# A change to a kernel

A Trainium2 kernel in Tile. Each change is traced through the code before it is run; then its result is given, and at the end why.

## The inputs

From the reference program:

~~~python
D_MODEL = 1024
BATCH = 1
SEQ = 256
DEPTH = 1
MLA_HEADS = 8
MLA_Q_LORA = 384
MLA_KV_LORA = 256
MLA_DN = 64
MLA_DR = 32
MLA_DV = 64
ROPE_THETA = 10000.0
Q_BLOCK = 128
SSM_HEADS = 16
SSM_HEAD_DIM = 64
SSM_D_INNER = SSM_HEADS * SSM_HEAD_DIM
SSM_GROUPS = 4
SSM_STATE = 64
SSM_CONV = 5
SSM_CHUNK = 128
SSM_CONV_DIM = SSM_D_INNER + 2 * SSM_GROUPS * SSM_STATE
CNV_CH = 512
CNV_WIDTH = 31
N_EXPERTS = 32
TOP_K = 4
D_FF = 1024
SWIGLU_LIMIT = 7.0
SWIGLU_ALPHA = 1.702
MOE_BLOCK = 128
DN_ALPHA = (2 * DEPTH) ** 0.25
DN_BETA = (8 * DEPTH) ** -0.25
IN_SIZES = (MLA_Q_LORA, MLA_KV_LORA, MLA_DR,
            SSM_D_INNER, SSM_CONV_DIM, 2 * SSM_HEADS,
            CNV_CH, CNV_CH,
            3 * D_MODEL)
N_IN = sum(IN_SIZES)
kernel_name = "hybrid_mla_ssd_conformer_moe_deepnorm"
~~~

The reference program's inputs, by name, type and shape:

~~~text
x: float32 [1, 256, 1024]
w_in: float32 [1, 1024, 7360]
b_in: float32 [1, 7360]
mla_q_norm: float32 [1, 384]
mla_kv_norm: float32 [1, 256]
mla_w_uq: float32 [1, 384, 768]
mla_w_ukv: float32 [1, 256, 1024]
w_br_attn: float32 [1, 512, 1024]
ssm_conv_w: float32 [1, 5, 1536]
ssm_conv_b: float32 [1, 1536]
ssm_dt_bias: float32 [1, 2, 16]
ssm_a_log: float32 [1, 2, 16]
ssm_d: float32 [1, 16]
ssm_norm: float32 [1, 1024]
w_br_ssm: float32 [1, 1024, 1024]
cnv_dw_w: float32 [1, 31, 512]
cnv_dw_b: float32 [1, 512]
cnv_ln_g: float32 [1, 512]
cnv_ln_b: float32 [1, 512]
w_br_conv: float32 [1, 512, 1024]
b_br_conv: float32 [1, 1024]
w_out: float32 [1, 1024, 1024]
ln1_g: float32 [1, 1024]
ln1_b: float32 [1, 1024]
router_w: float32 [1, 1024, 32]
router_b: float32 [1, 32]
moe_w_gate_up: float32 [1, 32, 1024, 2048]
moe_b_gate_up: float32 [1, 32, 2048]
moe_w_down: float32 [1, 32, 1024, 1024]
moe_b_down: float32 [1, 32, 1024]
ln2_g: float32 [1, 1024]
ln2_b: float32 [1, 1024]
~~~

## The kernel

This version passes the check below. Parts that the changes do not touch are left out, as marked.

~~~python
from contextlib import ExitStack
import numpy as np
import concourse.bass as bass
import concourse.tile as tile
from concourse import mybir
from concourse._compat import with_exitstack
F32 = mybir.dt.float32
F32R = mybir.dt.float32r
I32 = mybir.dt.int32
U32 = mybir.dt.uint32
AF = mybir.ActivationFunctionType
ALU = mybir.AluOpType
AX = mybir.AxisListType
PSUM = bass.MemoryType.PSUM
P = 128
D = 1024
S = 256
KT = D // P
HEADS = 8
DN, DR, DV = 64, 32, 64
QL, KVL = 384, 256
G = 4
NE = 32
FF = 1024
CAP = 64
TINY = 32
TOP = CAP + TINY
SL = 2 * TOP
LIMIT = 7.0
SIG_ALPHA = 1.702
DN_ALPHA = 2.0 ** 0.25
RSQRT_SEED = float(0x5F3759DF)
SCALE = (DN + DR) ** -0.5
UB = 8
NAHEAD = 4
NR = (11, 12, 14, 18, 19)
SLOTS = (9, 10, *range(9), *range(11, NR[4]))
XK = 2
LOW_POOL = tuple(u for u in range(3, 82) if u % 3 or u > 60 and u % 2)
MANUAL = {mybir.EngineType.PE}
OFF = dict(cq=0, ckv=384, kr=640, z=672, xbc=1696, dt=3232, a=3264, g=3776,
           ga=4288, gs=5312, gc=6336)
def _swap(c):
    return np.concatenate([c[16:32], c[0:16]])
SEQ = """
# ... lines 46 to 54 left out
ORDER = [(w.rstrip("0123456789"), int(w[len(w.rstrip("0123456789")):])) for w in SEQ.split()]
N_MIX = ORDER.index(("end", 0))
# ... lines 57 to 59 left out
    def proj(off):
        cols = off + r(P) if np.isscalar(off) else off
        for kt in range(KT):
            blocks.append(("w_in", kt * P, cols))
# ... lines 64 to 108 left out
BLOCKS, B_MIX = _plan()
NU = -(-len(BLOCKS) // UB)
VEC = {}
def _vec_plan():
    n = 0
    for name, w in (("b_g", 4), ("b_z", 8), ("b_gc", 8), ("b_ga", 8), ("b_gs", 8), ("cw5", 60), ("cb5", 12),
                    ("cw31", 128), ("clg", 4), ("clb", 4),
                    ("b_a", 4), ("b_xbc", 12), ("b_cq", 3), ("b_ckv", 2), ("b_kr", 1), ("cb31", 4),
                    ("qn", 3), ("kvn", 2), ("sn", 8), ("sd", 8), ("bbc", 8), ("lng", 8), ("lnb", 8)):
        VEC[name] = (n, w)
        n += w
    return n
NV = _vec_plan()
CST = {}
# ... lines 123 to 125 left out
    def add(name, a, part=0):
        a = np.asarray(a, np.float32)
        CST[name] = (part, n[part], a.shape[1])
        n[part] += a.shape[1]
        cols[part].append(a)
# ... lines 131 to 139 left out
    pos = np.arange(S, dtype=np.float32)
# ... lines 141 to 148 left out
    slot = np.stack([p % CAP, p % TINY, p % TINY + CAP, p + TOP, p + TOP + P], 1) + 1
# ... lines 150 to 153 left out
def tile_trunk(ctx, tc, xT_d, xn_d, wf_d, vec_d, row_d, rw_d, cst_d, cst2_d, rope_d, ln1_d, ln2_d,
               bgu_d, bdn_d, wgu_d, wdn_d, out_d):
    nc = tc.nc
    V, A, T, PO = nc.vector, nc.scalar, nc.tensor, nc.gpsimd
    p0 = ctx.enter_context(tc.tile_pool(name="p0", bufs=1))
    psums = ExitStack()
    psp = psums.enter_context(tc.tile_pool(name="psp", bufs=1, space=PSUM))
    def mm(name, shape=None):
        return psp.tile(shape or [P, 512], F32, tag="mm", name=name, bufs=4)
    def sm(name, shape=None):
        return psp.tile(shape or [P, 512], F32, tag="sm", name=name, bufs=4)
    cst = [p0.tile(list(CONSTS.shape), F32, name="cst"), None]
    def C(name, a=0, b=None):
        i, o, w = CST[name]
        return cst[i][:, o + a:o + (w if b is None else b)]
    def W(name, i):
        o, _ = VEC[name]
        return vec[:, o + i:o + i + 1]
    def WR(name):
        o, w = VEC[name]
        return vec[:, o:o + w]
    rings = {}
    def slot(n, name, shape, dt=F32):
        return rings[n].tile(shape, dt, tag=f"r{n}", name=name, bufs=1)
    def open_ring(name, lo, hi):
        pool = ctx.enter_context(tc.tile_pool(name=name, bufs=1, side="right", reuse_waits="tile"))
        rings.update({n: pool for n in range(lo, hi)})
    open_ring("ring", 0, NR[0])
    wps, frs, xhs, mix, early = [ExitStack() for _ in range(5)]
    wp = wps.enter_context(tc.tile_pool(name="wp", bufs=1))
    fr = frs.enter_context(tc.tile_pool(name="fr", bufs=1))
    fx = xhs.enter_context(tc.tile_pool(name="fx", bufs=1))
    m1 = mix.enter_context(tc.tile_pool(name="m1", bufs=1, side="right"))
    m0 = early.enter_context(tc.tile_pool(name="m0", bufs=1, side="right"))
    vec = wp.tile([P, NV], F32, name="vec")
    xraw = slot(0, "xraw", [P, KT, S])
    xh = fx.tile([P, KT, S], F32R, name="xh")
    xl = fx.tile([P, KT, S], F32R, name="xl")
    last = {}
# ... lines 193 to 195 left out
    def unit(u):
        if u not in units:
            raw = wp.tile([P, UB, P], F32, tag="raw", name=f"raw{u}", bufs=3)
            last["sp"] = nc.sync.dma_start(raw, wf_d[u].rearrange("p (b n) -> p b n", n=P))
            h = wp.tile([P, UB, P], F32R, tag="wh", name=f"wh{u}", bufs=3)
            l = wp.tile([P, UB, P], F32R, tag="wl", name=f"wl{u}", bufs=3)
# ... lines 202 to 212 left out
    def nxt(n=1):
        b = state["b"]
        state["b"] = b + n
        h, l = unit(b // UB)
        i = b % UB
        assert i + n <= UB
        if n == 1:
            return h[:, i], l[:, i]
        return (h[:, i:i + n].rearrange("p b n -> p (b n)"),
                l[:, i:i + n].rearrange("p b n -> p (b n)"))
# ... lines 223 to 230 left out
    cst[1] = m1.tile(list(CONSTS2.shape), F32, name="cst2")
    row = wp.tile([P, 3 * NE], F32, name="row")
    nc.sync.dma_start(row, row_d)
    def ln_tiles(pool, name):
        return [(pool.tile([P, 5], F32, name=f"{name}mv{c}"), pool.tile([P, 2, 6], F32, name=f"{name}st{c}"))
                for c in range(2)]
# ... lines 237 to 240 left out
    def acc3(ps, nk, mh, ml):
        for k in range(nk):
            wh, wl = nxt()
            T.matmul(ps, wh, mh(k), start=(k == 0), stop=False)
            T.matmul(ps, wh, ml(k), start=False, stop=False)
            T.matmul(ps, wl, mh(k), start=False, stop=(k == nk - 1))
    def rsqrt(r, v, t):
        V.tensor_scalar(r.bitcast(I32), v.bitcast(I32), -0.5, RSQRT_SEED, op0=ALU.mult, op1=ALU.add)
        for _ in range(3):
            V.tensor_mul(t, r, v)
            V.scalar_tensor_tensor(t, t, -0.5, r, op0=ALU.mult, op1=ALU.mult)
            V.scalar_tensor_tensor(r, t, 1.5, r, op0=ALU.add, op1=ALU.mult)
    def proj(name):
        ps = mm(name, [P, S])
        acc3(ps, KT, lambda k: xh[:, k], lambda k: xl[:, k])
        return ps
    def split(dst_h, dst_l, src):
        A.copy(dst_h, src)
        last["dve"] = V.tensor_sub(dst_l, src, dst_h.bitcast(F32))
    nh = sum(VEC["clb"])
    V.tensor_scalar_mul(vec[:, 0:nh], vec[:, 0:nh], 0.5)
    cvh = fr.tile([P, 4, S], F32R, name="cvh")
    cvl = fr.tile([P, 4, S], F32R, name="cvl")
    ssh = fr.tile([P, 8, S], F32R, name="ssh")
    ssl = fr.tile([P, 8, S], F32R, name="ssl")
    oth = fr.tile([P, 4, S], F32R, name="oth")
    otl = fr.tile([P, 4, S], F32R, name="otl")
    def tmp(name, shape=None, tag="t1", bufs=4, dt=F32, pool=None):
        return (pool or m1).tile(shape or [P, S], dt, tag=tag, name=name, bufs=bufs)
    UW, RW = S + 31, S + 28
# ... lines 271 to 279 left out
    xps = [m0.tile([P, S + 4], F32, name=f"xp{c}") for c in range(3)]
# ... lines 281 to 289 left out
    cq = m0.tile([P, 5, S], F32, name="cq")
    cqh = m0.tile([P, 5, S], F32R, name="cqh")
    cql = m0.tile([P, 5, S], F32R, name="cql")
    nc.sync.dma_start(tab, rope_d)
    dtv = m1.tile([P, 2, NE], F32, name="dtv")
    av = m1.tile([P, 2, NE], F32, name="av")
    rr = m1.tile([P, 2, NE], F32, name="rr")
    csT = m1.tile([64, S], F32R, name="csT")
    selr = m1.tile([P, NE], F32R, name="selr")
    def colsum(name, t):
        ps = sm(name, [P, 2])
        for c in range(2):
            T.matmul(ps[:, c:c + 1], t[:, c * P:(c + 1) * P], C("ones", 0, 1), start=True, stop=True)
        return ps
    def fold(name, src):
        t = tmp(name)
        V.tensor_reduce(t, src.rearrange("p c n -> p n c"), axis=AX.X, op=ALU.add)
        return t
    def spread(name, col):
        ps = sm(name, [P, S])
        for c in range(2):
            T.matmul(ps[:, c * P:(c + 1) * P], col[:, c:c + 1].to_broadcast([P, P]), C("ident"),
                     start=True, stop=True)
        return ps
    def rstd(name, ps, n, eps):
        w = m1.tile([P, 3, 2], F32, tag="rst", name=name + "w", bufs=4)
        V.tensor_scalar(w[:, 0], ps, 1.0 / n, eps, op0=ALU.mult, op1=ALU.add)
        rsqrt(w[:, 1], w[:, 0], w[:, 2])
        return w[:, 1]
    def do_cnv(c):
        pa = proj(f"pa{c}")
        at = tmp(f"cav{c}")
        A.activation(at, pa, AF.Identity, bias=W("b_a", c), scale=1.0)
# ... lines 323 to 325 left out
        A.activation(th, pg, AF.Tanh, bias=W("b_g", c), scale=0.5)
# ... lines 327 to 338 left out
        py = sm(f"cvy{c}", [P, S])
# ... lines 340 to 349 left out
        acc = tmp(f"xacc{t}", tag="xacc", bufs=3, pool=m0)
# ... lines 351 to 355 left out
        dst = xs[:, t] if t < 8 else bmat[:, t - 8] if t < 10 else cmat[:, t - 10]
        V.scalar_tensor_tensor(dst, th, 1.0, acc, op0=ALU.add, op1=ALU.mult)
    def do_dt(_):
        sc = m0
# ... lines 360 to 363 left out
        dtr = sc.tile([P, 2, NE], F32, name="dtr")
        V.tensor_tensor(dtr, pdt, dtb.unsqueeze(1).to_broadcast([P, 2, NE]), op=ALU.add)
        ee = sc.tile([P, 2, NE], F32, name="ee")
        A.activation(ee, dtr, AF.Abs)
        A.activation(ee, ee, AF.Exp, scale=-1.0)
        sv = sc.tile([P, 2, NE], F32, name="sv")
# ... lines 370 to 372 left out
        zz = sc.tile([P, 2, NE], F32, name="zz")
        V.tensor_mul(zz, sv, sv)
        qq = sc.tile([P, 2, NE], F32, name="qq")
# ... lines 376 to 378 left out
        V.scalar_tensor_tensor(qq, qq, 1.0, sv, op0=ALU.add, op1=ALU.mult)
        V.tensor_scalar(dtr, dtr, 0.0, 0.5, op0=ALU.max, op1=ALU.mult)
        V.tensor_add(dtv, dtr, qq)
        V.tensor_scalar_mul(dtv, dtv, 2.0)
        na = sc.tile([P, NE], F32, name="na")
# ... lines 384 to 389 left out
        for c in range(2):
# ... lines 391 to 397 left out
            r2 = sc.tile([P, 2, NE], F32, name=f"r2{c}")
# ... lines 399 to 407 left out
    def do_cq(t):
        pc = proj(f"pc{t}")
        A.activation(cq[:, t], pc, AF.Identity, bias=W("b_cq", t) if t < 3 else W("b_ckv", t - 3), scale=1.0)
    def do_kr(_):
        pk = proj("pkr")
        kro = tmp("kro")
        V.scalar_tensor_tensor(kro[0:64], pk[0:64], W("b_kr", 0)[0:64], tab[0:64], op0=ALU.add, op1=ALU.mult)
        A.activation(kro[64:96], pk[64:96], AF.Identity, bias=W("b_kr", 0)[64:96], scale=1.0)
        dts.append(kro)
        yield
        pkk = sm("pkk", [P, S])
        T.matmul(pkk, C("addm")[0:64], kro[0:64], start=True, stop=True)
        A.copy(krr, pkk)
# ... lines 421 to 429 left out
        for (lo, n, gn), r in zip(parts, rs):
# ... lines 431 to 433 left out
    def do_z(t):
        pz = proj(f"pz{t}")
        if not szs:
            szs.append(slot(8, "sz", [P, 8, S]))
        sz = szs[0]
        th = tmp(f"zth{t}")
        A.activation(th, pz, AF.Tanh, bias=W("b_z", t), scale=0.5)
        zv = tmp(f"zv{t}")
        A.activation(zv, pz, AF.Identity, bias=W("b_z", t), scale=0.5)
        V.scalar_tensor_tensor(sz[:, t], th, 1.0, zv, op0=ALU.add, op1=ALU.mult)
    def do_v(_):
        pv = [mm(f"pv{c}") for c in range(2)]
        for k in range(2):
            wh, wl = nxt(4)
            for c in range(2):
                lh = cqh[:, 3 + k, c * P:(c + 1) * P]
                ll = cql[:, 3 + k, c * P:(c + 1) * P]
                T.matmul(pv[c], lh, wh, start=(k == 0), stop=False)
                T.matmul(pv[c], lh, wl, start=False, stop=False)
                T.matmul(pv[c], ll, wh, start=False, stop=(k == 1))
        for c in range(2):
            A.copy(vt[:, c], pv[c])
    def do_qk(j):
        for i in range(2):
            pq = mm(f"pq{j}{i}", [P, S])
            acc3(pq, 3, lambda k: cqh[:, k], lambda k: cql[:, k])
            n_, r_ = (slice(0, 64), slice(64, 128)) if i == 0 else (slice(64, 128), slice(0, 64))
            A.copy(qts[n_, j, i], pq[n_])
            V.tensor_mul(qts[r_, j, i], pq[r_], tab[r_])
            A.copy(kts[r_, j, i], krr[r_])
        pkn = mm(f"pkn{j}", [P, S])
        acc3(pkn, 2, lambda k: cqh[:, 3 + k], lambda k: cql[:, 3 + k])
        A.copy(kts[0:64, j, 0], pkn[0:64])
        A.copy(kts[64:128, j, 1], pkn[64:128])
# ... lines 468 to 506 left out
    def do_mid(_):
        early.close()
        m2s.append(mix.enter_context(tc.tile_pool(name="m2", bufs=1, side="right", reuse_waits="tile")))
# ... lines 510 to 558 left out
        py = sm(f"py{g}", [P, 2, S])
# ... lines 560 to 589 left out
    def do_conf(_):
# ... lines 591 to 593 left out
        w = m1.tile([P, 2], F32, name="cvm")
# ... lines 595 to 597 left out
        V.tensor_tensor(cacc, cacc, rm.unsqueeze(1).to_broadcast([P, 4, S]), op=ALU.subtract)
# ... lines 599 to 605 left out
        V.tensor_tensor(cacc, cacc, r.unsqueeze(1).to_broadcast([P, 4, S]), op=ALU.mult)
# ... lines 607 to 613 left out
    def do_g(d):
        for key in ("gc", "ga", "gs"):
            pg = proj(f"pg_{key}{d}")
            th = fr.tile([P, S], F32, tag="gth", name=f"th_{key}{d}", bufs=3 * NAHEAD)
            A.activation(th, pg, AF.Tanh, bias=W("b_" + key, d), scale=0.5)
            if key == "gc":
                PO.tensor_scalar_add(th, th, 1.0)
            gths[(key, d)] = th
            yield
# ... lines 623 to 643 left out
    pre = {}
    def ring_tile(name, n=None):
        if n is None:
            n = nload[0]
            nload[0] += 1
        return slot(SLOTS[n % NR[4]], f"ew{n}_{name}", [P, 2048])
    def do_pre(n):
        e, u = divmod(n, 12)
        assert n == nload[0]
        t, src = ring_tile(f"{e}_{u}"), rows_of(e, u)
        extra.extend([lambda a=a: nc.sync.dma_start(t[:, a:a + 1024], src[:, a:a + 1024]) for a in (0, 1024)])
        pre[(e, u)] = shaped(t, u)
    def rows_of(e, u):
        return wgu_v[e, u] if u < 8 else wdn_v[e, (u - 8) // 2, u % 2]
    def shaped(t, u):
        return t if u < 8 else t.rearrange("p (k n) -> p k n", k=2)
    def load(e, u, n=None, eng=nc.sync):
        if (e, u) in pre:
            return pre.pop((e, u))
        t = ring_tile(f"{e}_{u}", n)
        eng.dma_start(t, rows_of(e, u))
        return shaped(t, u)
    nx, m2s, ys, dts, gths, att, mx, late, szs = [0], [], [], [], {}, {}, [], {}, []
    steps = dict(cnv=do_cnv, x=do_x, dt=do_dt, cq=do_cq, kr=do_kr, cqn=do_cqn, z=do_z, v=do_v, qk=do_qk,
                 att=do_att, mid=do_mid, ssd=do_ssd, nrm=do_norm, conf=do_conf, g=do_g, pre=do_pre, br=do_br)
    live = {}
    def advance(kind, i):
        if (kind, i) in live:
            next(live[kind, i], None)
        else:
            live[kind, i] = steps[kind](i) or iter(())
            next(live[kind, i], None)
# ... lines 676 to 679 left out
    lnp = ctx.enter_context(tc.tile_pool(name="lnp", bufs=1, side="right"))
    rw = lnp.tile([P, KT, NE], F32, name="rw")
    bgu_t = lnp.tile([P, 1024], F32R, name="bgu_t")
    bdn_t = lnp.tile([P, 512], F32R, name="bdn_t")
    rcs = lnp.tile([P, 2, NE], F32, name="rcs")
    lnr = lnp.tile([16, P], F32, name="lnr")
    lgb = lnp.tile([P, 2, KT], F32, name="lgb")
    V.tensor_copy(lgb.rearrange("p i k -> p (i k)"), vec[:, VEC["lng"][0]:VEC["lng"][0] + 2 * KT])
    def hi_lo(name):
        return [lnp.tile([P, 2048], F32R, tag="hl" + x, name=name + x, bufs=1) for x in "hl"]
# ... lines 690 to 697 left out
    def biases():
        for t_, d_, n in ((bgu_t, bgu_d, 1024), (bdn_t, bdn_d, 512)):
            b_ = wp.tile([P, UB, P], F32, tag="raw", name=f"bst{n}", bufs=3).rearrange("p b n -> p (b n)")[:, 0:n]
            nc.sync.dma_start(b_, d_)
            A.copy(t_, b_)
            V.tensor_sub(t_[64:128], b_[64:128], t_[64:128].bitcast(F32))
    def router_weights():
        w2 = fr.tile([P, S], F32, tag="gth", name="rwb", bufs=3 * NAHEAD).rearrange("p (k e) -> p k e", k=KT)
        V.tensor_tensor(w2, rw, lgb[:, 1].unsqueeze(2).to_broadcast([P, KT, NE]), op=ALU.mult)
        V.tensor_reduce(rcs[:, 1], w2.rearrange("p k e -> p e k"), axis=AX.X, op=ALU.add)
        V.tensor_tensor(rw, rw, lgb[:, 0].unsqueeze(2).to_broadcast([P, KT, NE]), op=ALU.mult)
        V.tensor_reduce(rcs[:, 0], rw.rearrange("p k e -> p e k"), axis=AX.X, op=ALU.add)
        ps = sm("prcs", [P, 2, NE])
        T.matmul(ps, C("ones"), rcs, start=True, stop=True)
        V.tensor_copy(rcs, ps)
        V.tensor_add(rcs[:, 1], rcs[:, 1], row[:, 2 * NE:3 * NE])
# ... lines 714 to 725 left out
    xp_ = ctx.enter_context(tc.tile_pool(name="xnp", bufs=1, side="right", reuse_waits="tile"))
    xn = xp_.tile([P, 2, D], F32, name="xn")
# ... lines 728 to 731 left out
    held = []
    def out(group, c, ns):
        for kk, wh, wl in group:
            for i, (st, mv) in enumerate(((mxh, wh), (mxh, wl), (mxl, wh))):
                for n in ns:
                    T.matmul(pw[c][n], st[:, kk, c * P:(c + 1) * P], mv[:, n * 512:(n + 1) * 512],
                             start=(kk == 0 and i == 0), stop=(kk == 7 and i == 2))
# ... lines 739 to 750 left out
    def ln_steps(mv, st):
        r, v, t = mv[:, 3:4], mv[:, 1:2], mv[:, 2:3]
        steps = [lambda: V.bn_aggr(mv[:, 0:2], st), lambda: V.tensor_scalar_add(v, v, 1e-5),
                 lambda: V.tensor_scalar(r.bitcast(I32), v.bitcast(I32), -0.5, RSQRT_SEED,
                                         op0=ALU.mult, op1=ALU.add)]
        for _ in range(3):
            steps += [lambda: V.tensor_mul(t, r, v),
                      lambda: V.scalar_tensor_tensor(t, t, -0.5, r, op0=ALU.mult, op1=ALU.mult),
                      lambda: V.scalar_tensor_tensor(r, t, 1.5, r, op0=ALU.add, op1=ALU.mult)]
        return steps
    def zip_run(*lists):
        for i in range(max(map(len, lists))):
            for l in lists:
                if i < len(l):
                    l[i]()
# ... lines 766 to 773 left out
    mo = ctx.enter_context(tc.tile_pool(name="mo", bufs=1, reuse_waits="tile"))
    nh_, nl_ = [t.rearrange("p (c n) -> p c n", c=2) for t in hi_lo("n")]
    acc = xn
    x1t = [mo.tile([P, KT, SL], F32, tag="xg", name=f"x1t{c}", bufs=2)[:, :, 0:P] for c in range(2)]
    blt = mo.tile([P, NE, 2], F32R, name="blt")
    Gm = [mo.tile([P, NE], F32, name=f"Gm{c}") for c in range(2)]
    rank = [mo.tile([P, NE], F32, name=f"rank{c}") for c in range(2)]
    rankT = mo.tile([P, S], F32R, name="rankT")
    cnt = mo.tile([P, NE + 1], I32, name="cnt")
    size = mo.tile([P, NE], I32, name="size")
    base = mo.tile([P, NE], F32, name="base")
    idr = mo.tile([P, P], F32R, name="idr")
    ohp = [mo.tile([P, 2, SL], F32R, tag="ohp", name="ohp0", bufs=2)]
    chain = ExitStack()
    ch = chain.enter_context(tc.tile_pool(name="ch", bufs=1, reuse_waits="tile"))
    pl, prk = [None, None], [None, None]
    Pm = [ch.tile([P, NE], F32, name=f"Pm{c}") for c in range(2)]
    eq = [ch.tile([P, 4, NE], F32, name=f"eq{c}") for c in range(2)]
    v8 = [ch.tile([P, 8], F32, name=f"v8{c}") for c in range(2)]
    ge = [ch.tile([P, 4], F32, name=f"ge{c}") for c in range(2)]
    gs = [ch.tile([P, 2], F32, name=f"gs{c}") for c in range(2)]
    nrm = None
    def residual(c, n):
        ns = slice(n * 512, (n + 1) * 512)
        V.scalar_tensor_tensor(xn[:, c, ns], pw[c][n], 0.5, xn[:, c, ns], op0=ALU.mult, op1=ALU.add)
    def bns(c, n):
        V.bn_stats(lnv[c][1][:, n], xn[:, c, n * 512:(n + 1) * 512])
    def ln_row(i):
        pb = bank(i, f"lnr{i}", [P, 4, P])
        for k in range(4):
            r = i * 4 + k
            T.matmul(pb[:, k], C("ident")[0:16, r:r + 1].to_broadcast([16, P]), lnr, start=True, stop=True)
        return pb.rearrange("p a b -> p (a b)")
    def turn(c):
        for hf in range(2):
            ptp = mm(f"x1tp{c}{hf}", [P, 4, P])
            for k in range(4):
                kk = hf * 4 + k
                T.transpose(ptp[:, k], xn[:, c, kk * P:(kk + 1) * P], C("ident"))
            A.copy(x1t[c][:, hf * 4:hf * 4 + 4], ptp)
    def raw_logits(c, ks=range(KT)):
        if pl[c] is None:
            pl[c] = sm(f"plg{c}", [P, NE])
        for k in ks:
            T.matmul(pl[c], x1t[c][:, k], rw[:, k], start=(k == 0), stop=(k == KT - 1))
    def norm(c):
        mv = lnv[c][0]
        V.scalar_tensor_tensor(mv[:, 4:5], mv[:, 0:1], -1.0, mv[:, 3:4], op0=ALU.mult, op1=ALU.mult)
        A.activation(nrm[c], xn[:, c], AF.Identity, bias=mv[:, 4:5], scale=mv[:, 3:4])
    def low(c, n, eng):
        h = slice(n * 512, (n + 1) * 512)
        eng.tensor_tensor(nl_[:, c, h], nrm[c][:, h], nh_[:, c, h].bitcast(F32), op=ALU.subtract)
    def choose(c):
        lg = ch.tile([P, NE], F32, tag="lg", name=f"lg{c}", bufs=1)
        i8 = ch.tile([P, 8], U32, name=f"i8{c}")
        f8 = ch.tile([P, 8], F32, name=f"f8{c}")
        mv = lnv[c][0]
        return [
            lambda: V.scalar_tensor_tensor(lg, pl[c], mv[:, 3:4], rcs[:, 1], op0=ALU.mult, op1=ALU.add),
            lambda: V.scalar_tensor_tensor(lg, rcs[:, 0], mv[:, 4:5], lg, op0=ALU.mult, op1=ALU.add),
            lambda: V.max(v8[c], lg),
            lambda: V.max_index(i8, v8[c], lg),
            lambda: V.tensor_copy(f8, i8),
            lambda: V.tensor_tensor(eq[c], C("iota_e").unsqueeze(1).to_broadcast([P, 4, NE]),
                                    f8[:, 0:4].unsqueeze(2).to_broadcast([P, 4, NE]), op=ALU.is_equal),
            lambda: V.tensor_reduce(Pm[c], eq[c].rearrange("p k e -> p e k"), axis=AX.X, op=ALU.add)]
    def ranks(c):
        if c == 0:
            prk[0] = sm("prk0", [P, NE])
        T.matmul(prk[c], C("uf"), Pm[c], start=(c == 0), stop=True)
        if c == 0:
            prk[1] = sm("prk1", [P, NE])
            T.matmul(prk[1], C("ones"), Pm[0], start=True, stop=False)
    def exps(c):
        A.mul(gs[c][:, 0:1], v8[c][:, 0:1], -1.0)
        A.activation(ge[c], v8[c][:, 0:4], AF.Exp, bias=gs[c][:, 0:1], scale=1.0, accum_out=gs[c][:, 1:2])
    def gates(c):
        gq = eq[c]
        V.reciprocal(gs[c][:, 1:2], gs[c][:, 1:2])
        V.tensor_scalar_mul(ge[c], ge[c], gs[c][:, 1:2])
        V.tensor_tensor(gq, eq[c], ge[c].unsqueeze(2).to_broadcast([P, 4, NE]), op=ALU.mult)
        V.tensor_reduce(Gm[c], gq.rearrange("p k e -> p e k"), axis=AX.X, op=ALU.add)
    def onehot(dst, c, e0):
        V.tensor_tensor(dst[:, c, 0:P].rearrange("p (r s) -> p r s", r=2),
                        C("iota_s", 0, CAP).unsqueeze(1).to_broadcast([P, 2, CAP]),
                        rank[c][:, e0:e0 + 2].unsqueeze(2).to_broadcast([P, 2, CAP]), op=ALU.is_equal)
    def onehot_small(dst, c, e):
        V.tensor_scalar(small(dst, c, e), C("iota_s", 0, TINY), base[:, e:e + 1], rank[c][:, e:e + 1],
                        op0=ALU.add, op1=ALU.is_equal)
    def wide(t, c, e):
        return t[:, c, (e % 2) * CAP:(e % 2 + 1) * CAP]
    def small(t, c, e):
        return t[:, c, P + (e % 2) * TINY:P + (e % 2 + 1) * TINY]
    def gather(dst, oh, k0, name):
        n = oh.shape[-1]
        pt = sm(f"pgx{name}{k0}", [P, 2, n])
        for k in (k0, k0 + 1):
            for c in range(2):
                for i, src in enumerate((nh_, nl_)):
                    T.matmul(pt[:, k - k0], src[:, c, k * P:(k + 1) * P], oh[:, c],
                             start=(c == 0 and i == 0), stop=(c == 1 and i == 1))
        for k in (k0, k0 + 1):
            xcopy(dst(k), pt[:, k - k0], k, k // 2 % 2)
    def xcopy(dst, src, k, vector=False):
        if vector:
            V.tensor_scalar(dst, src, lgb[:, 0, k:k + 1], lgb[:, 1, k:k + 1], op0=ALU.mult, op1=ALU.add)
        else:
            A.activation(dst, src, AF.Identity, scale=lgb[:, 0, k:k + 1], bias=lgb[:, 1, k:k + 1])
    def gather_first(c, hf):
        for k in range(4):
            kk = 4 * hf + k
            T.matmul(pgd[hf][:, k], nrm[c][:, kk * P:(kk + 1) * P], ohp[0][:, c, 0:P].bitcast(F32),
                     start=(c == 0 and k == 0), stop=(c == 1 and k == 3))
    def sizes(e):
        return [nc.values_load(size[0:1, e:e + 1], engines=g, min_val=0, max_val=2,
                               skip_runtime_bounds_check_because="a sum of two comparisons of a count")
                for g in ((ENG.PE,), (ENG.Activation, ENG.DVE), (ENG.PE, ENG.Activation, ENG.DVE))]
    def more_columns(e, both, pg, rows):
        with tc.If(both > 1):
            for k in range(KT):
                for c in range(2):
                    for i, src in enumerate(rows):
                        oh = small(ohp[0], c, e)
                        l = src[c][:, k * P:(k + 1) * P]
                        T.matmul(pg[:, k], l, oh.bitcast(F32) if len(rows) == 1 else oh,
                                 start=(c == 0 and i == 0), stop=(c == 1 and i == len(rows) - 1))
            for k in range(KT):
                xcopy(small(xg0, k, e), pg[:, k], k)
    def bias_lhs(e):
        bl = mo.tile([P, 2, CAP], F32R, tag="bl", name=f"bl{e}", bufs=2)
        V.tensor_copy(bl, blt[:, e].bitcast(F32).unsqueeze(2).to_broadcast([P, 2, CAP]))
        return bl.rearrange("p a b -> p (a b)")
    ENG = mybir.EngineType
    PO.memset(rankT.bitcast(F32), 0.0)
    with tc.manual_schedule():
        def part(c, n):
            out(held, c, (n,))
        def stats(c, n):
            residual(c, n)
            bns(c, n)
# ... lines 914 to 927 left out
        lnt = ch.tile([P, 2, D], F32, name="lnt")
        nrm = [ch.tile([P, D], F32, name=f"nrm{c}") for c in range(2)]
# ... lines 930 to 952 left out
        V.tensor_scalar(base, pn, float(CAP), float(CAP), op0=ALU.is_gt, op1=ALU.mult)
        few = ch.tile([P, NE], F32, tag="lg", name="few", bufs=1)
        V.tensor_scalar(few, pn, float(TINY), None, op0=ALU.is_gt)
        V.scalar_tensor_tensor(size, pn, float(CAP), few, op0=ALU.is_gt, op1=ALU.add)
# ... lines 957 to 959 left out
        xg0 = mo.tile([P, KT, SL], F32, tag="xg", name="xg0", bufs=2)
# ... lines 961 to 979 left out
        cmx = ch.tile([P, 1], F32, name="cmx")
# ... lines 981 to 993 left out
    ex = ctx.enter_context(tc.tile_pool(name="ex", bufs=1, reuse_waits="tile"))
    psums.close()
    pse = ctx.enter_context(tc.tile_pool(name="pse", bufs=1, space=PSUM, reuse_waits="tile"))
    def bank(i, name, shape=None):
        return pse.tile(shape or [P, 512], F32, tag=f"g{i}", name=name, bufs=1)
    def sm(name, shape=None):
        return pse.tile(shape or [P, 512], F32, tag="sm", name=name, bufs=2)
    def quarter(w, h, q):
        return w.rearrange("p (g n) -> p g n", g=2)[:, :, h * 512 + q * 256:h * 512 + (q + 1) * 256]
    def gate_tiles(name):
        return [ex.tile([P, 256], F32, tag=t, name=f"{t}{name}", bufs=b) for t, b in (("gv", 2), ("sg", 2), ("uv", 3))]
    def swiglu_into(tiles, ps):
        gv, sg, uv = tiles
        V.tensor_scalar_min(gv, ps[:, 0:256], LIMIT)
        A.activation(sg, gv, AF.Tanh, scale=0.5 * SIG_ALPHA)
        V.tensor_scalar(uv, ps[:, 256:512], LIMIT, -LIMIT, op0=ALU.min, op1=ALU.max)
        V.scalar_tensor_tensor(gv, sg, 1.0, gv, op0=ALU.add, op1=ALU.mult)
        V.scalar_tensor_tensor(uv, uv, 1.0, gv, op0=ALU.add, op1=ALU.mult)
    def gate_mm(pgs, lhs, e):
        for c in range(2):
            l = lhs(c).bitcast(F32)
            n = l.shape[-1]
            for h in range(P // n):
                T.matmul(pgs[h * n:(h + 1) * n], l, Gm[c][:, e:e + 1], start=(c == 0), stop=(c == 1))
    def slots(sc, pbr, slot_, e):
        if slot_ == 1:
            V.tensor_scalar(sc, pbr[:, 0:S], base[:, e:e + 1], C("slot", 1, 2), op0=ALU.subtract, op1=ALU.is_equal)
        else:
            V.tensor_scalar(sc, pbr[:, 0:S], C("slot", slot_, slot_ + 1), None, op0=ALU.is_equal)
    def swiglu(ps, name):
        gv = ex.tile([P, 256], F32, tag="gv", name=f"gv{name}", bufs=2)
        V.tensor_scalar_min(gv, ps[:, 0:256], LIMIT)
        sg = ex.tile([P, 256], F32, tag="sg", name=f"sg{name}", bufs=2)
        A.activation(sg, gv, AF.Tanh, scale=0.5 * SIG_ALPHA)
        uv = ex.tile([P, 256], F32, tag="uv", name=f"uv{name}", bufs=3)
        V.tensor_scalar(uv, ps[:, 256:512], LIMIT, -LIMIT, op0=ALU.min, op1=ALU.max)
        V.scalar_tensor_tensor(gv, sg, 1.0, gv, op0=ALU.add, op1=ALU.mult)
        V.scalar_tensor_tensor(uv, uv, 1.0, gv, op0=ALU.add, op1=ALU.mult)
        return uv
    def alternate(uv, j):
        return uv.rearrange("t (p j) -> t j p", j=2)[:, j]
    def turned(uv, name, pT=None):
        if pT is None:
            pT = sm(f"pT{name}", [P, 2, P])
        for j in range(2):
            T.transpose(pT[:, j], alternate(uv, j), C("ident"))
        hT = ex.tile([P, 2, P], F32, tag="hT", name=f"hT{name}", bufs=4)
        A.activation(hT, pT, AF.Copy, scale=0.5)
        return hT
    def gate_slots(lhs, e, name):
        pgs = sm(f"pgs{name}", [P, 1])
        for c in range(2):
            l = lhs(c).bitcast(F32)
            n = l.shape[-1]
            for h in range(P // n):
                T.matmul(pgs[h * n:(h + 1) * n], l, Gm[c][:, e:e + 1], start=(c == 0), stop=(c == 1))
        gsl = ex.tile([P, 2], F32, tag="gsl", name=f"gsl{name}", bufs=4)[:, 0:1]
        V.tensor_copy(gsl, pgs)
        return gsl
    def scatter_lhs(e, slot_, sc, name):
        pbr = sm(f"pbr{name}", [P, S])
        T.matmul(pbr, idr[:, e:e + 1].to_broadcast([P, P]), rankT, start=True, stop=True)
        slots(sc, pbr, slot_, e)
    def weigh(pY, gsl, yh, yl):
        A.activation(yh, pY, AF.Copy, scale=gsl)
        V.scalar_tensor_tensor(yl, pY, gsl, yh.bitcast(F32), op0=ALU.mult, op1=ALU.subtract)
    def scatter(pos, c, sc, ys, start=True):
        for i, y in enumerate(ys):
            for n in range(2):
                r = slice(n * 64, (n + 1) * 64)
                T.matmul(pos[n], sc[r, c * P:(c + 1) * P], y[r], start=(start and i == 0), stop=(i == 1))
    def add(c, n, po):
        dst = acc[:, c, n * 512:(n + 1) * 512]
        V.tensor_add(dst, dst, po)
    def flush(prev, cs=(0, 1)):
        if prev:
            e, sc, yh, yl = prev
            for c in cs:
                pos = [sm(f"pos{e}{c}{n}") for n in range(2)]
                scatter(pos, c, sc, (yh, yl))
                for n in range(2):
                    add(c, n, pos[n])
    def grp(t, g):
        return t[g * TINY:(g + 1) * TINY]
    def hint(e):
        if e == LATE - 1:
            tc.mark_branch_hint_location("overflow", hint="LikelyTaken",
                                         engines=(ENG.PE, ENG.Activation, ENG.DVE))
    def expert(e, oh, xg, bl, wt, prev, cur, fill):
        pe, da, both = first if e == 0 else sizes(e)
        lo = (e % 2) * CAP
        s_ = slice(lo, lo + CAP)
        x_ = slice(P + (e % 2) * TINY, P + (e % 2 + 1) * TINY)
        _, sc, yh, yl = cur
        if e == 1:
            more_columns(e, both, bank(5, f"pgs{e}", [P, KT, TINY]), ([nh_[:, c] for c in range(2)], [nl_[:, c] for c in range(2)]))
        pL = [bank(2 + q, f"pGL{e}{q}") for q in range(2)]
        pS = bank(4, f"pGS{e}")
        def up_many(k0):
            if k0 == 0:
                for q in range(2):
                    T.matmul(pL[q], bl, bgu_t[:, q * 512:(q + 1) * 512], start=True, stop=False)
            for k in (k0, k0 + 1):
                for q in range(2):
                    for h in range(2):
                        T.matmul(pL[q][h * 64:(h + 1) * 64].rearrange("p (g n) -> p g n", g=2),
                                 xg[:, k, s_], quarter(wt[k], h, q), start=False, stop=(k == KT - 1))
        def up_four(k0):
            if k0 == 0:
                for g, (h, q) in enumerate(QUARTERS):
                    T.matmul(grp(pS, g), bl[:, g * TINY:(g + 1) * TINY].bitcast(F32),
                             bgu_t[:, q * 512:(q + 1) * 512].bitcast(F32), start=True, stop=False)
            for k in (k0, k0 + 1):
                for g, (h, q) in enumerate(QUARTERS):
                    T.matmul(grp(pS, g).rearrange("p (g n) -> p g n", g=2), xg[:, k, x_],
                             quarter(wt[k], h, q), start=False, stop=(k == KT - 1))
        for k0 in range(0, KT, 2):
            with tc.If(pe > 0):
                up_many(k0)
            with tc.If(pe != 1):
                up_four(k0)
            if k0 <= 2:
                flush(prev, (k0 // 2,))
            elif k0 == 4:
                aux = bank(5, f"aux{e}", [P, S + 2])
                T.matmul(aux[:, 0:S], idr[:, e:e + 1].to_broadcast([P, P]), rankT, start=True, stop=True)
                gate_mm(aux[:, S:S + 1], lambda c: wide(oh, c, e), e)
                gate_mm(aux[:, S + 1:S + 2], lambda c: small(oh, c, e), e)
                gsl = ex.tile([P, 2], F32, tag="gsl", name=f"gsl{e}", bufs=4)
                V.tensor_copy(gsl, aux[:, S:S + 2])
        uv = [gate_tiles(f"{e}_{q}") for q in range(2)]
        with tc.If(da > 0):
            for q in range(2):
                swiglu_into(uv[q], pL[q])
        uv.append(gate_tiles(f"{e}_2"))
        with tc.If(da != 1):
            swiglu_into(uv[2], pS)
        fill()
        pY = [bank(i, f"pY{e}{i}") for i in range(2)]
        pTL = bank(2, f"pTL{e}", [P, 2, 2, P])
        pTS = bank(4, f"pTS{e}", [P, 2, P])
        hT = [ex.tile([P, 2, P], F32, tag="hT", name=f"hT{e}{i}", bufs=4) for i in range(3)]
        with tc.If(both > 0):
            hint(e)
            T.matmul(pY[0], bl, bdn_t, start=True, stop=False)
            for q in range(2):
                for j in range(2):
                    T.transpose(pTL[:, q, j], alternate(uv[q][2], j), C("ident"))
                A.activation(hT[q], pTL[:, q], AF.Copy, scale=0.5)
            slots(sc, aux, 0, e)
            for b in range(2):
                for h in range(2):
                    for j in range(2):
                        for n in range(2):
                            T.matmul(pY[0][n * 64:(n + 1) * 64], hT[b][:, j, h * CAP:(h + 1) * CAP],
                                     wt[KT + 2 * b + h][:, j, n * 512:(n + 1) * 512],
                                     start=False, stop=(b == 1 and h == 1 and j == 1))
            weigh(pY[0], gsl[:, 0:1], yh, yl)
        with tc.If(both > 1):
            for c in range(2):
                pos = [sm(f"pom{e}{n}") if c == 0 else bank(2 + n, f"pom{e}{n}") for n in range(2)]
                scatter(pos, c, sc, (yh, yl))
                for n in range(2):
                    add(c, n, pos[n])
        with tc.If(both != 1):
            hint(e)
            for n in range(2):
                T.matmul(grp(pY[1], 2 * n), bl[:, n * CAP:n * CAP + TINY].bitcast(F32), bdn_t.bitcast(F32),
                         start=True, stop=False)
            for j in range(2):
                T.transpose(pTS[:, j], alternate(uv[2][2], j), C("ident"))
            A.activation(hT[2], pTS, AF.Copy, scale=0.5)
            for b in range(2):
                for h in range(2):
                    down_quarter(pY[1], hT[2], wt[KT + 2 * b + h], b, h)
            slots(sc, aux, 1, e)
            weigh(pY[1], gsl[:, 1:2], yh, yl)
    QUARTERS = [(h, q) for h in range(2) for q in range(2)]
    def down_quarter(pY, hT, w, b, h):
        g = 2 * h + b
        for j in range(2):
            for n in range(2):
                T.matmul(grp(pY, 2 * n + j), hT[:, j, g * TINY:(g + 1) * TINY],
                         w[:, j, n * 512:(n + 1) * 512],
                         start=(j == 1 and (b, h) == (0, 0)), stop=((b, h) == (1, 1)))
    def pe_order():
        return tc.manual_schedule(engines={mybir.EngineType.PE})
    def heavy_onehot(e, part):
        oh = ex.tile([P, 2, P], F32R, tag="sg", name=f"ohx{e}h{part}", bufs=2)
        for c in range(2):
            V.tensor_scalar(oh[:, c], C("iota_s"), rank[c][:, e:e + 1], -float(TOP + part * P),
                            op0=ALU.subtract, op1=ALU.is_equal)
        return oh
    def heavy_gather(e, part, ohx):
        nm = f"{e}h{part}"
        rows = [ex.tile([P, 2, P], F32, tag=("gv", "uv")[i % 2], name=f"xgx{nm}{i}", bufs=2 + i % 2) for i in range(4)]
        for k0 in range(0, KT, 2):
            gather(lambda k: rows[k // 2][:, k % 2], ohx, k0, nm)
        return rows
    def heavy(e, part, wt, cur):
        nm = f"{e}h{part}"
        ohx = heavy_onehot(e, part)
# ... lines 1196 to 1201 left out
        for k in range(KT):
            for h, q in qs:
                T.matmul(ps[h, q].rearrange("p (g n) -> p g n", g=2), xgx[k // 2][:, k % 2], quarter(wt[k], h, q),
                         start=False, stop=(k == KT - 1))
        gsl = gate_slots(lambda c: ohx[:, c], e, nm)
        _, sc, yh, yl = cur
        scatter_lhs(e, 3 + part, sc, nm)
        hT = {hq: turned(swiglu(ps[hq], f"{nm}_{hq[0]}{hq[1]}"), f"{nm}_{hq[0]}{hq[1]}") for hq in qs}
        for n in range(2):
            pY = bank(n, f"pY{nm}{n}")
            T.matmul(pY, bls[n], bdn_t, start=True, stop=False)
            for b in range(2):
                for h in range(2):
                    for j in range(2):
                        T.matmul(pY, hT[h, b][:, j], wt[KT + 2 * b + h][:, j, n * 512:(n + 1) * 512],
                                 start=False, stop=(b == 1 and h == 1 and j == 1))
            weigh(pY, gsl, yh, yl)
            for c in range(2):
                po = sm(f"pos{nm}{c}{n}")
                for i, y in enumerate((yh, yl)):
                    T.matmul(po, sc[:, c * P:(c + 1) * P], y, start=(i == 0), stop=(i == 1))
                add(c, n, po)
    parked = (ex.tile([P, S], F32R, name="sc"), ex.tile([P, 512], F32R, name="yh"),
              ex.tile([P, 512], F32R, name="yl"))
    ALL = (ENG.PE, ENG.Activation, ENG.DVE, ENG.Pool)
    def count(e, engines):
        return nc.values_load(cnt[P - 1:P, e:e + 1], engines=engines, min_val=0, max_val=S,
                              skip_runtime_bounds_check_because="a count of the 256 tokens")
    LATE = NE - 4
    def columns(dst, e0):
        with tc.issue_after(last["ch"].ins):
            for c in range(2):
                onehot(dst, c, e0)
                for i in range(2):
                    onehot_small(dst, c, e0 + i)
    ohn, xgn, nbl = ohp[0], xg0, bl0
    prev = None
    for e in range(NE):
        more = e // 2 + 1 < NE // 2
        if e % 2 == 0:
            oh, xg = ohn, xgn
            if more:
                ohn = mo.tile([P, 2, SL], F32R, tag="ohp", name=f"ohp{e + 2}", bufs=2)
                xgn = mo.tile([P, KT, SL], F32, tag="xg", name=f"xg{e + 2}", bufs=2)
                columns(ohn, e + 2)
        def fill(e=e, more=more):
            if more:
                for k0 in (0, 2) if e % 2 == 0 else (4, 6):
                    gather(lambda k: xgn[:, k], ohn, k0, str(e))
        wt = [load(e, u) for u in range(12)]
        bl = nbl
        if e + 1 < NE:
            nbl = bias_lhs(e + 1)
        if e == LATE:
            flush(prev)
            prev = None
            free = [nload[0] + i for i in range(4)]
            with tc.If(count(NE, ALL) > TOP, label="overflow"):
                for x in range(NE):
                    with tc.If(count(x, ALL) > TOP):
                        for part in range(2):
                            heavy(x, part, [load(x, u, free[u % 4], PO) for u in range(12)], (f"{x}x", *parked))
        cur = (e, *parked)
        with pe_order():
            expert(e, oh, xg, bl, wt, prev, cur, fill)
        prev = cur
    with tc.manual_schedule():
        mv2 = ex.tile([P, 2, 5], F32, name="mv2")
        st2 = ex.tile([P, 2, 2, 6], F32, name="st2")
        _, sc, yh, yl = prev
        pz = [[None, None], [None, None]]
        def total(c):
            for n in range(2):
                pz[c][n] = bank(4 + n, f"pz{c}{n}") if c else sm(f"pz{c}{n}")
                if c == 0:
                    T.matmul(pz[c][n], C("ident"), acc[:, c, n * 512:(n + 1) * 512], start=True, stop=False)
            scatter(pz[c], c, sc, (yh, yl), start=(c == 1))
        def add1(n):
            dst = acc[:, 1, n * 512:(n + 1) * 512]
            V.tensor_add(dst, dst, pz[1][n])
            pz[1][n] = dst
        def bns2(c, n):
            V.bn_stats(st2[:, c, n], pz[c][n])
        def finish(c):
            yo, mv = acc[:, c], mv2[:, c]
            mean, rs = mv[:, 0:1], mv[:, 3:4]
            lo, hi = slice(0, 512), slice(512, D)
            def scaled(n, q):
                A.activation(yo[:, q], pz[c][n], AF.Identity, bias=mv[:, 4:5], scale=rs)
                V.tensor_tensor(yo[:, q], yo[:, q], lg[n], op=ALU.mult)
            def low1():
                if c:
                    V.scalar_tensor_tensor(yo[:, lo], yo[:, lo], mean, lg[0], op0=ALU.subtract, op1=ALU.mult)
                else:
                    scaled(0, lo)
            def high():
                scaled(1, hi)
                for i in range(2):
                    q = slice(512 + i * 256, 768 + i * 256)
                    PO.tensor_tensor(yo[:, q], yo[:, q], lb[i], op=ALU.add)
            def low2():
                if c:
                    V.scalar_tensor_tensor(yo[:, lo], yo[:, lo], rs, lg[2], op0=ALU.mult, op1=ALU.add)
                else:
                    V.tensor_tensor(yo[:, lo], yo[:, lo], lg[2], op=ALU.add)
            def store():
                for q in (lo, hi):
                    nc.sync.dma_start(out_d[c * P:(c + 1) * P, q], yo[:, q])
            return low1, high, low2, store
        total(0)
        total(1)
        lg = [ln_row(i) for i in range(4)]
        lb = [ex.tile([P, 256], F32, tag="hT", name=f"lb{i}", bufs=4) for i in range(2)]
        for i in range(2):
            A.copy(lb[i], lg[3][:, i * 256:(i + 1) * 256])
        bns2(0, 0)
        bns2(0, 1)
        add1(0)
        add1(1)
        V.bn_aggr(mv2[:, 0, 0:2], st2[:, 0])
        bns2(1, 0)
        bns2(1, 1)
# ... lines 1324 to 1331 left out
_INS = ["xT", "xn", "wf", "vec", "row", "rw", "cst", "cst2", "rope", "ln1", "ln2", "bgu", "bdn", "wgu", "wdn"]
_OUT = (1, S, D)
def pack(inputs):
# ... lines 1335 to 1343 left out
    def put(name, a):
        o, w = VEC[name]
        vec[:, o:o + w] = a
    def cols(a):
        return a.reshape(-1, P).T
# ... lines 1349 to 1353 left out
    put("b_kr", np.concatenate([kr, _swap(kr), np.tile(b[OFF["dt"]:OFF["dt"] + NE], 2)])[:, None])
# ... lines 1355 to 1373 left out
    arrays = {
        "xT": kp(x.T), "xn": x, "wf": wf,
        "vec": vec, "row": np.tile(row[None], (P, 1)), "rw": kp(f["router_w"][0]),
# ... lines 1377 to 1383 left out
def kernel(**inputs):
# ... lines 1385 to 1389 left out
    for name in _INS:
        a = packed[name]
        arrays[f"in_{name}_dram"] = a
        args.append(nc.dram_tensor(f"in_{name}_dram", a.shape, mybir.dt.from_np(a.dtype), kind="ExternalInput").ap())
    args.append(nc.dram_tensor("out_0_dram", (S, D), F32, kind="ExternalOutput").ap())
# ... lines 1395 to 1399 left out
~~~

## The check

Each version is built for the chip and then run in the instruction-level simulator with its race detector on. The run must end, and the outputs must be finite and agree with the reference within bounds. A version can fail by a data race, a semaphore race, a deadlock, NaN or inf, wrong values, a read of memory that it has not written, or a refusal by the build. The simulator fills memory that was never written with NaN and refuses most reads of bytes that still belong to an earlier tile. Tile gives a tile its slot at its first write; tiles of one tag take their slots in the order in which the code first writes them, while other ready work may be reordered; a deadlock over slots is found when the kernel is built.

## Change 1, to the kernel above

~~~diff
--- before.py
+++ after.py
@@ -799,7 +799,7 @@
     def bns(c, n):
         V.bn_stats(lnv[c][1][:, n], xn[:, c, n * 512:(n + 1) * 512])
     def ln_row(i):
-        pb = bank(i, f"lnr{i}", [P, 4, P])
+        pb = bank((0, 1, 4, 5)[i], f"lnr{i}", [P, 4, P])
         for k in range(4):
             r = i * 4 + k
             T.matmul(pb[:, k], C("ident")[0:16, r:r + 1].to_broadcast([16, P]), lnr, start=True, stop=True)
@@ -1057,11 +1057,11 @@
     def weigh(pY, gsl, yh, yl):
         A.activation(yh, pY, AF.Copy, scale=gsl)
         V.scalar_tensor_tensor(yl, pY, gsl, yh.bitcast(F32), op0=ALU.mult, op1=ALU.subtract)
-    def scatter(pos, c, sc, ys, start=True):
+    def scatter(pos, c, sc, ys, start=True, last=True):
         for i, y in enumerate(ys):
             for n in range(2):
                 r = slice(n * 64, (n + 1) * 64)
-                T.matmul(pos[n], sc[r, c * P:(c + 1) * P], y[r], start=(start and i == 0), stop=(i == 1))
+                T.matmul(pos[n], sc[r, c * P:(c + 1) * P], y[r], start=(start and i == 0), stop=(last and i == 1))
     def add(c, n, po):
         dst = acc[:, c, n * 512:(n + 1) * 512]
         V.tensor_add(dst, dst, po)
@@ -1129,10 +1129,24 @@
         with tc.If(da != 1):
             swiglu_into(uv[2], pS)
         fill()
+        if e == NE - 1:
+            keep(0, 0)
+            keep(0, 1)
+            keep(1, 0)
         pY = [bank(i, f"pY{e}{i}") for i in range(2)]
         pTL = bank(2, f"pTL{e}", [P, 2, 2, P])
         pTS = bank(4, f"pTS{e}", [P, 2, P])
         hT = [ex.tile([P, 2, P], F32, tag="hT", name=f"hT{e}{i}", bufs=4) for i in range(3)]
+        def down_many(b):
+            for h in range(2):
+                for j in range(2):
+                    for n in range(2):
+                        T.matmul(pY[0][n * 64:(n + 1) * 64], hT[b][:, j, h * CAP:(h + 1) * CAP],
+                                 wt[KT + 2 * b + h][:, j, n * 512:(n + 1) * 512],
+                                 start=False, stop=(b == 1 and h == 1 and j == 1))
+        def down_four(b):
+            for h in range(2):
+                down_quarter(pY[1], hT[2], wt[KT + 2 * b + h], b, h)
         with tc.If(both > 0):
             hint(e)
             T.matmul(pY[0], bl, bdn_t, start=True, stop=False)
@@ -1141,20 +1155,7 @@
                     T.transpose(pTL[:, q, j], alternate(uv[q][2], j), C("ident"))
                 A.activation(hT[q], pTL[:, q], AF.Copy, scale=0.5)
             slots(sc, aux, 0, e)
-            for b in range(2):
-                for h in range(2):
-                    for j in range(2):
-                        for n in range(2):
-                            T.matmul(pY[0][n * 64:(n + 1) * 64], hT[b][:, j, h * CAP:(h + 1) * CAP],
-                                     wt[KT + 2 * b + h][:, j, n * 512:(n + 1) * 512],
-                                     start=False, stop=(b == 1 and h == 1 and j == 1))
-            weigh(pY[0], gsl[:, 0:1], yh, yl)
-        with tc.If(both > 1):
-            for c in range(2):
-                pos = [sm(f"pom{e}{n}") if c == 0 else bank(2 + n, f"pom{e}{n}") for n in range(2)]
-                scatter(pos, c, sc, (yh, yl))
-                for n in range(2):
-                    add(c, n, pos[n])
+            down_many(0)
         with tc.If(both != 1):
             hint(e)
             for n in range(2):
@@ -1163,9 +1164,25 @@
             for j in range(2):
                 T.transpose(pTS[:, j], alternate(uv[2][2], j), C("ident"))
             A.activation(hT[2], pTS, AF.Copy, scale=0.5)
-            for b in range(2):
-                for h in range(2):
-                    down_quarter(pY[1], hT[2], wt[KT + 2 * b + h], b, h)
+            down_four(0)
+        with tc.If(pe > 0):
+            down_many(1)
+        with tc.If(pe != 1):
+            down_four(1)
+        with tc.If(da > 0):
+            weigh(pY[0], gsl[:, 0:1], yh, yl)
+        if e == NE - 1:
+            keep(1, 1)
+        with tc.If(both > 1):
+            for c in range(2):
+                if e == NE - 1:
+                    scatter(pz[c], c, sc, (yh, yl), start=False, last=False)
+                    continue
+                pos = [sm(f"pom{e}{n}") if c == 0 else bank(2 + n, f"pom{e}{n}") for n in range(2)]
+                scatter(pos, c, sc, (yh, yl))
+                for n in range(2):
+                    add(c, n, pos[n])
+        with tc.If(da != 1):
             slots(sc, aux, 1, e)
             weigh(pY[1], gsl[:, 1:2], yh, yl)
     QUARTERS = [(h, q) for h in range(2) for q in range(2)]
@@ -1228,6 +1245,10 @@
         return nc.values_load(cnt[P - 1:P, e:e + 1], engines=engines, min_val=0, max_val=S,
                               skip_runtime_bounds_check_because="a count of the 256 tokens")
     LATE = NE - 4
+    pz = [[None, None], [None, None]]
+    def keep(c, n):
+        pz[c][n] = bank(3 - n, f"pz{c}{n}") if c else sm(f"pz{c}{n}")
+        T.matmul(pz[c][n], C("ident"), acc[:, c, n * 512:(n + 1) * 512], start=True, stop=False)
     def columns(dst, e0):
         with tc.issue_after(last["ch"].ins):
             for c in range(2):
@@ -1269,17 +1290,6 @@
         mv2 = ex.tile([P, 2, 5], F32, name="mv2")
         st2 = ex.tile([P, 2, 2, 6], F32, name="st2")
         _, sc, yh, yl = prev
-        pz = [[None, None], [None, None]]
-        def total(c):
-            for n in range(2):
-                pz[c][n] = bank(4 + n, f"pz{c}{n}") if c else sm(f"pz{c}{n}")
-                if c == 0:
-                    T.matmul(pz[c][n], C("ident"), acc[:, c, n * 512:(n + 1) * 512], start=True, stop=False)
-            scatter(pz[c], c, sc, (yh, yl), start=(c == 1))
-        def add1(n):
-            dst = acc[:, 1, n * 512:(n + 1) * 512]
-            V.tensor_add(dst, dst, pz[1][n])
-            pz[1][n] = dst
         def bns2(c, n):
             V.bn_stats(st2[:, c, n], pz[c][n])
         def finish(c):
@@ -1291,7 +1301,7 @@
                 V.tensor_tensor(yo[:, q], yo[:, q], lg[n], op=ALU.mult)
             def low1():
                 if c:
-                    V.scalar_tensor_tensor(yo[:, lo], yo[:, lo], mean, lg[0], op0=ALU.subtract, op1=ALU.mult)
+                    V.scalar_tensor_tensor(yo[:, lo], pz[c][0], mean, lg[0], op0=ALU.subtract, op1=ALU.mult)
                 else:
                     scaled(0, lo)
             def high():
@@ -1308,16 +1318,17 @@
                 for q in (lo, hi):
                     nc.sync.dma_start(out_d[c * P:(c + 1) * P, q], yo[:, q])
             return low1, high, low2, store
-        total(0)
-        total(1)
-        lg = [ln_row(i) for i in range(4)]
-        lb = [ex.tile([P, 256], F32, tag="hT", name=f"lb{i}", bufs=4) for i in range(2)]
+        for c in range(2):
+            scatter(pz[c], c, sc, (yh, yl), start=False)
+        lg = {i: ln_row(i) for i in (0, 3, 1, 2)}
+        kept = ring_tile("rows")
+        A.copy(kept[:, 0:512], lg[0])
+        lg[0] = kept[:, 0:512]
+        lb = [kept[:, 512 + i * 256:768 + i * 256] for i in range(2)]
         for i in range(2):
             A.copy(lb[i], lg[3][:, i * 256:(i + 1) * 256])
         bns2(0, 0)
         bns2(0, 1)
-        add1(0)
-        add1(1)
         V.bn_aggr(mv2[:, 0, 0:2], st2[:, 0])
         bns2(1, 0)
         bns2(1, 1)
~~~

### Trace

1. Hunks in order.
   - `ln_row`: bank tags g0–g3 become g0, g1, g4, g5.
   - `scatter`: new `last` gates the stop flag.
   - `expert`: three `keep` calls at e=31 after `fill()`; `down_many` and `down_four` split the down projection by b.
   - `expert`, blocks: new order `both>0`, `both!=1`, `pe>0`, `pe!=1`, `da>0` weigh, `keep(1,1)`, `both>1` scatter, `da!=1` slots and weigh.
   - New `pz` and `keep`: c=0 in tag sm, c=1 in g3 and g2.
   - Tail: `total` and `add1` go; `low1` reads `pz[c][0]`; `kept` comes from the weight ring; `lb` leaves tag hT.

2. PSUM room. Tags g0–g5 have one buffer each and sm has two, so eight banks. At e=31 the order per tag is:
   - g0: pY[0], then lnr0.
   - g1: pY[1], then lnr1.
   - g2: pL[0], pTL, then pz11.
   - g3: pL[1], then pz10.
   - g4: pS, pTS, then lnr2.
   - g5: aux, then lnr3.
   - sm: four `pos31..` tiles, then pz00 and pz01.

   Does anything need sm after pz takes both slots? `more` is 15+1 < 16, false, so `fill` gathers nothing; the `both > 1` body takes `continue` before `sm(f"pom...")`; the printed tail uses only `bank`. No later sm request remains to wait on pz.

3. Can `keep(1,0)` wait for ever on g3? Its earlier holder pL[1] is last read by `swiglu_into(uv[q], pL[q])`, emitted before `fill()` and needing only matmuls already issued on PE. Likewise pz11 waits on pTL, whose last reader is `A.activation(hT[q], pTL[:, q]...)` in the first block. The pz00 slot waits for `add` on the last flush tiles, emitted at k0=0 and 2. Every wait points backward.

4. Does `keep` read a complete `acc`? It multiplies `C("ident")` by `acc[:, c, ...]`. Contributions through expert 30 enter by `flush(prev, (k0 // 2,))` in expert 31: c=0 at k0=0, c=1 at k0=2; all `keep` calls follow k0=6. Expert 30's heavier part was added in its own `both > 1` block, and overflow work ran at e=28. Expert 31's own parts go directly into pz. Nothing is lost or doubled.

5. Accumulation flags. For each pz bank: `keep` start=True over 128 partitions and 512 columns; if size is 2, two matmuls start=False, stop=False; at the tail two more start=False, with stop at i=1. The Trainium skill on PSUM says `first_mm` clears the `has_written` bits of the bank on the quadrants written and later matmuls add where the bit is set. No second start reaches those four banks. The old c=1 route via `add1` becomes the same sum inside PSUM. With K=64, n=0 uses rows 0–63 in its bank and n=1 rows 64–127 in a different bank, so the two row tiles do not share one. The identity writes precede them on PE, whose matmuls the skill gives as starting and completing in program order.

6. Split down projection. Size 0 runs four only, 1 many only, 2 both.
   - Many: bias start=True, `down_many(0)` runs h=0,1, then `down_many(1)` ends with stop at (1,1,1).
   - Four: biases start quadrants 0 and 2; `down_quarter` b=0, h=0, j=1 starts quadrants 1 and 3; b=1, h=1 stops.

   For size 2 the calls interleave, but pY[0] is g0 and pY[1] is g1, so neither start clears the other. The b,h sequence within each is unchanged.

7. Are new conditional bodies on engines that hold the register? `pe` is loaded on PE and guards only matmuls. `da` is on ACT and DVE and guards `weigh` (A, V) and `slots` (V). `both` is on all three; at e=31 its `>1` body has only PE work, within that set. All three load the same `size` entry, so a tile written under one is read under an agreeing one. hT[0] and hT[1] come from `both>0`; hT[0] is read there and hT[1] under `pe>0`; hT[2] from `both!=1`, read there and under `pe!=1`. No unwritten hT is read.

8. sc, yh, yl at size 2. Order: slot 0 into sc, weigh pY[0], scatter, then slot 1 into sc, weigh pY[1]. Slot 1's overwrite is emitted after the scatter reads, and Tile orders that reuse. At size 1 the last pair stays; at size 0 only slot 1 writes. The next flush or tail scatter sees the right pair. aux in g5 lives until the second `slots`, and lnr3 is requested later.

9. hT has four slots and three tiles per expert, now held slightly longer. Expert e+1's tiles wait for reads in expert e, all earlier in PE order. In `heavy` at e=28 four `turned` tiles follow expert 27's end; those readers are already emitted.

10. Tail operands. `low1` for c=1: in0 `pz[1][0]` in PSUM, in1 `lg[0]` now in `kept`, SBUF; one PSUM tensor, as the skill requires of VectorE. `scaled` reads pz on ACT, then VectorE multiplies SBUF `yo` by PSUM lg[1]. `low2` has yo and lg[2]. GpSimd reads `lb`, slices of SBUF `kept`. Columns 0:512, 512:768, 768:1024 are written by `A.copy` before use and fit 2048. The dict order 0,3,1,2 keeps the keys used.

11. `kept` slot. The loop takes 12×32=384 loads; overflow passes explicit n. So n=384, 384 mod 19 = 4, SLOTS[4]=2; earlier holder 365 is expert 30, unit 5, last read by expert 30's up matmuls. Same shape `[P, 2048]` F32, so no growth. No load follows it.

12. Removed names: `add1` and `total` have no printed caller left. Lines 1324–1331 are left out and may hold the finishing calls; nothing is assumed from them. bn_stats for c=1 reads complete pz banks after the scatter, and yo's overwrite of acc comes after `keep` read it.

13. Weighing: no fault followed through. The riskiest access is pz held open in both sm slots and g2, g3 across conditionals; it is closed by `continue` before the pom tiles and the remapped `(0, 1, 4, 5)[i]`. Residual risk is the unseen tail. The expected result is a pass.

Verdict before the run: it passes the check (chance of passing: 85 in 100).

### Result

The version passed the check.

## Why change 1 passed

A near version deadlocked:

~~~text
DeadlockException: Deadlock detected!
Tile ew379_31_6_27267 (needed by I-27268, InstDMACopy from kernel.py::664) is waiting for a slot of tag 'r18' of pool 'ring4' (bufs=1); all of that tag's slots are held by ew360_ln_26897.
If the tiles on a line above must be live at the same time, raise bufs= for their tag or give some of them another tag.
  line 1397, in kernel: with tile.TileContext(nc) as tc:
~~~

From that version to this one (the hunks that bear on the fault; 3 others are left out):

~~~diff
--- before.py
+++ after.py
@@ -800,9 +800,9 @@
         V.bn_stats(lnv[c][1][:, n], xn[:, c, n * 512:(n + 1) * 512])
     def ln_row(i):
-        pb = sm(f"lnr{i}", [P, 4, P])
+        pb = bank((0, 1, 4, 5)[i], f"lnr{i}", [P, 4, P])
         for k in range(4):
             r = i * 4 + k
             T.matmul(pb[:, k], C("ident")[0:16, r:r + 1].to_broadcast([16, P]), lnr, start=True, stop=True)
-        A.copy(lnrows[0][:, i * 512:(i + 1) * 512], pb.rearrange("p a b -> p (a b)"))
+        return pb.rearrange("p a b -> p (a b)")
     def turn(c):
         for hf in range(2):
@@ -1238,5 +1246,5 @@
                               skip_runtime_bounds_check_because="a count of the 256 tokens")
     LATE = NE - 4
-    lnrows, pz = [], [[None, None], [None, None]]
+    pz = [[None, None], [None, None]]
     def keep(c, n):
         pz[c][n] = bank(3 - n, f"pz{c}{n}") if c else sm(f"pz{c}{n}")
@@ -1262,8 +1270,4 @@
                 for k0 in (0, 2) if e % 2 == 0 else (4, 6):
                     gather(lambda k: xgn[:, k], ohn, k0, str(e))
-            if e == NE - 3:
-                lnrows.append(ring_tile("ln"))
-                for i in range(4):
-                    ln_row(i)
         wt = [load(e, u) for u in range(12)]
         bl = nbl
@@ -1315,8 +1319,13 @@
                     nc.sync.dma_start(out_d[c * P:(c + 1) * P, q], yo[:, q])
             return low1, high, low2, store
-        lg = [lnrows[0][:, i * 512:(i + 1) * 512] for i in range(4)]
-        lb = [lg[3][:, i * 256:(i + 1) * 256] for i in range(2)]
         for c in range(2):
             scatter(pz[c], c, sc, (yh, yl), start=False)
+        lg = {i: ln_row(i) for i in (0, 3, 1, 2)}
+        kept = ring_tile("rows")
+        A.copy(kept[:, 0:512], lg[0])
+        lg[0] = kept[:, 0:512]
+        lb = [kept[:, 512 + i * 256:768 + i * 256] for i in range(2)]
+        for i in range(2):
+            A.copy(lb[i], lg[3][:, i * 256:(i + 1) * 256])
         bns2(0, 0)
         bns2(0, 1)
~~~

The easiest place to break was the weight ring. `ring_tile` gives tile n the tag `SLOTS[n % NR[4]]`, one buffer per tag, 19 tags. A tile held to the end blocks the load 19 numbers later.

The near version ran `lnrows.append(ring_tile("ln"))` in `fill` at `e == NE - 3`, expert 29. Loads 348 to 359 had been numbered, so the tile was 360, and 360 % 19 = 18 gives r18. Its readers, through `lg` and `lb`, come in the tail. Expert 31's loads then run from 373 to 384, and 379 is unit 6: also r18. Expert 31's up matmuls read that weight as `wt[6]`, and the tail follows them, so the load and the tail wait for each other. The message names this pair: `ew379_31_6` waiting on `ew360_ln`.

This version writes `kept = ring_tile("rows")` after the last expert. Loads are 0 to 383; `kept` is 384, index 4, tag r2. Its last holder is 365, expert 30's unit 5, already read by earlier matmuls, and no later load asks for r2. The rows are now built in PSUM banks in the tail: rows 0 and 3 are copied into `kept`, and rows 1 and 2 are read from their banks. The rule comes from the code's ring and the message.

On a chip. No chip run of this version is shown, and a pass in the simulator leaves that open.

The trace in hindsight. The forecast was right. Step 11 decided it: 12×32=384, 384 mod 19 = 4, r2, earlier holder 365, and "No load follows it" all recount. The near run's `ew379_31_6`, shifted by one extra tile, fits that numbering. Steps 2 and 3 also close the PSUM waits. Step 2 misnames one item: `flush` unpacks `e` from `prev`, so the sm tiles in expert 31 are `pos30..`, not `pos31..`; the room it counts is unaffected. Step 13 ranked the pz banks as riskiest; the near run's failure was in the ring that step 11 had closed. Step 12 left the unseen tail lines open, and step 9's count for `heavy` partly rests on left-out lines; the pass settles the first for the simulator, and the second, a question of slots, was settled when the kernel was built.

To carry over. When a long-lived tile is taken from a rotating ring of single-buffer tags, compute its number and tag, and check whether any load one or more whole turns later takes the same tag before the tile's last reader can run.
